# A change to a kernel

A Trainium2 kernel in raw Bass. Each change is traced through the code before it is run; then its result is given, and at the end why.

## The inputs

From the reference program:

~~~python
D_MODEL = 1024
BATCH = 1
SEQ = 256
DEPTH = 2
MEM_LEN = 256
N_BRANCHES = 4
MIX_WIDTH = D_MODEL // N_BRANCHES
HEAD_DIM = 64
MIX_HEADS = MIX_WIDTH // HEAD_DIM
NSA_CMP_LEN = 32
NSA_CMP_STRIDE = 16
NSA_SLC_LEN = 64
NSA_TOP_N = 8
NSA_WINDOW = 512
Q_BLOCK = 128
FORCE_BONUS = 1e4
N_BUCKETS = 32
MAX_DISTANCE = 128
RET_CHUNK = 128
ROPE_BASE = 10000.0
RET_NORM_EPS = 1e-5
RWKV_DECAY_LORA = 32
RWKV_AAA_LORA = 32
RWKV_GATE_LORA = 64
RWKV_GN_EPS = 64e-5
RWKV_SIZES = (MIX_WIDTH, MIX_WIDTH, MIX_WIDTH, RWKV_DECAY_LORA, RWKV_AAA_LORA, RWKV_GATE_LORA)
RWKV_COLS = sum(RWKV_SIZES)
CONV_WIDTH = 3
XA_HEADS = 4
XA_HEAD_DIM = D_MODEL // XA_HEADS
D_FF = 4 * D_MODEL
IN_SIZES = (MIX_WIDTH, 6 * HEAD_DIM, 3 * MIX_HEADS, 4 * MIX_WIDTH, RWKV_COLS, 3 * MIX_WIDTH, N_BRANCHES * D_MODEL)
IN_COLS = sum(IN_SIZES)
RMS_EPS = 1e-6
NEG_INF = -1e30
DEPTH_2 = 1
D_MIX = D_MODEL
SB_HEAD_DIM = 64
D_SB = D_MIX // 2
SB_HEADS = D_SB // SB_HEAD_DIM
BLOCK_Q = 128
LRU_BLOCKS = 4
def setup_inputs(seed=0):
    out = dict(first_inputs(seed))
    for name, value in second_inputs(seed + 1).items():
        if name != "x":
            out[name + "_2"] = value
    return out
def setup_inputs(seed=0):
    import zlib
    import numpy as np
    out = dict(_drawn_inputs(seed))
    spreads = {}
    factors = {'nsa_cmp_pe': 4.692,
     'ret_norm_g': 5.121,
     'rwkv_w2': 3.081,
     'rwkv_a0': 2.768,
     'rwkv_k_k': 5.525,
     'rwkv_k_a': 4.495,
     'rwkv_ln_g': 5.468,
     'rwkv_ln_b': 5.367,
     'ln_xa_pre': 2.763,
     'ln_xa_post': 2.814,
     'ln_mlp_pre': 2.766,
     'ln_mlp_post': 2.922,
     'q_norm_g_2': 8.0,
     'k_norm_g_2': 6.375,
     'lru_conv_b_2': 6.573,
     'lru_wa_2': 2.692,
     'lru_ba_2': 22.869,
     'lru_bx_2': 8.0,
     'conf_dw_b_2': 5.305,
     'conf_ln_g_2': 4.628,
     'conf_ln_b_2': 64.0,
     'conf_pw_b_2': 6.47,
     'norm2_g_2': 4.125}
    for name, (base, spread) in spreads.items():
        noise = np.random.default_rng([zlib.crc32(name.encode()), seed]).standard_normal(out[name].shape)
        drawn = base * np.exp(spread * noise) if base else spread * noise
        out[name] = jnp.asarray(drawn.astype(out[name].dtype))
    for name, factor in factors.items():
        out[name] = (out[name] * factor).astype(out[name].dtype)
    return out
~~~

## The kernel

This version passes the check below. Parts that the changes do not touch are left out, as marked.

~~~python
import collections
import itertools
import math
from contextlib import ExitStack
import numpy as np
import concourse.bass as bass
from concourse import mybir
F32 = mybir.dt.float32
FR = mybir.dt.float32r
ALU = mybir.AluOpType
ACT = mybir.ActivationFunctionType
AX = mybir.AxisListType
MUL, ADD, SUB, MAX = ALU.mult, ALU.add, ALU.subtract, ALU.max
# ... lines 14 to 36 left out
PAR2_COLS = Cols([("qg", 1), ("kg", 1), ("cw", 8), ("cb", 2),
                   ("wa", 256), ("wx", 256), ("ba", 2), ("bx", 2), ("lam", 2), ("db", 2),
                   ("lng", 2), ("lnb", 2), ("pw", 512), ("pb", 2), ("og", 8), ("rt", 288)])
GAINS = ("ln_mix_post", "ln_xa_post", "ln_mlp_post", "ln_mix_pre", "ln_mem", "ln_xa_pre", "ln_mlp_pre")
def shape_constants():
# ... lines 42 to 92 left out
    for nm, v in (("eps6", 1e-6), ("eps5", 1e-5), ("eps64", 64e-5), ("tiny", 1e-36)):
        put(nm, np.full((128, 1), v, np.float32))
# ... lines 95 to 140 left out
class Seq:
    def __init__(self, eng=None):
        self.e, self.seen = eng, {}
    def wait_ge(self, sem, value):
        if value > self.seen.get(sem.name, 0):
            self.seen[sem.name] = value
            if self.e is not None:
                self.e.wait_ge(sem, value)
    def matmul(self, o, a, b, start, stop, skip_group_check=False):
        return Nothing() if self.e is None else self.e.matmul(o, a, b, start=start, stop=stop,
                                                              skip_group_check=skip_group_check)
    def transpose(self, o, a, ident):
        return Nothing() if self.e is None else self.e.transpose(o, a, ident)
    def activation(self, o, a, f, bias=0.0, scale=1.0, accum_out=None):
        if self.e is None:
            return Nothing()
        if accum_out is None:
            return self.e.activation(o, a, f, bias=bias, scale=scale)
        return self.e.activation(o, a, f, bias=bias, scale=scale, accum_out=accum_out)
    def tensor_tensor(self, o, a, b, op):
        return Nothing() if self.e is None else self.e.tensor_tensor(o, a, b, op)
    def tensor_scalar(self, o, a, s1, s2, op0, op1=None):
        if self.e is None:
            return Nothing()
        if op1 is None:
            return self.e.tensor_scalar(o, a, s1, None, op0)
        return self.e.tensor_scalar(o, a, s1, s2, op0, op1)
    def scalar_tensor_tensor(self, o, a, s, b, op0, op1):
        return Nothing() if self.e is None else self.e.scalar_tensor_tensor(out=o, in0=a, scalar=s, in1=b,
                                                                            op0=op0, op1=op1)
    def tensor_tensor_scan(self, o, a, b, s, op0, op1):
        return Nothing() if self.e is None else self.e.tensor_tensor_scan(o, a, b, s, op0, op1)
    def tensor_copy(self, o, a):
        return Nothing() if self.e is None else self.e.tensor_copy(o, a)
    def tensor_reduce(self, o, a, op):
        return Nothing() if self.e is None else self.e.tensor_reduce(o, a, AX.X, op)
    def reciprocal(self, o, a):
        return Nothing() if self.e is None else self.e.reciprocal(o, a)
    def memset(self, o, v):
        return Nothing() if self.e is None else self.e.memset(o, v)
    def dma_start(self, o, a):
        return Nothing() if self.e is None else self.e.dma_start(o, a)
# ... lines 183 to 201 left out
        b, before = self.take(name)
# ... lines 203 to 210 left out
def build(nc, W, CW, CS, CO, PR, PR2, GB, x_in, mem_in, out, scratch, bias_d, gate_d):
    ctx = ExitStack()
    with ctx:
# ... lines 214 to 218 left out
        X = sb("resid", 2048)
# ... lines 220 to 235 left out
        psum = ctx.enter_context(nc.psum_tensor("psum", [128, 8, 512], F32))
        def sem(name):
            return ctx.enter_context(nc.semaphore(name))
        s_pe, s_act, s_dve, s_pool = sem("tensor_done"), sem("scalar_done"), sem("vector_done"), sem("pool_done")
# ... lines 240 to 245 left out
        P, A, V, G = Count(s_pe), Count(s_act), Count(s_dve), Count(s_pool)
        engines = (P, A, V, G)
        banks = collections.defaultdict(int)
# ... lines 249 to 264 left out
        Xv = X[:, :].rearrange("p (t d) -> p t d", t=2)
        hTv, axv = pair8(ht), pair8(ax)
# ... lines 267 to 269 left out
        def half(b, q=None):
            v = psum[:, b, :].rearrange("p (q n) -> p q n", q=2)
            return v if q is None else v[:, q, :]
# ... lines 273 to 278 left out
        def rows_of(e):
            return slice(64 * e, 64 * e + 64)
# ... lines 281 to 296 left out
        def norm_place():
            n = Place()
            n.junk, n.rs, n.xn = al(1024), al(8), al(2, 1024)
# ... lines 300 to 303 left out
        for l in range(2):
# ... lines 305 to 369 left out
            L.mem, L.junk, L.rs, L.tmp, L.rs2 = al(2, 1024), al(1024), al(8), al(1024), al(8)
            L.nxa = Place()
            L.nxa.junk, L.nxa.rs, L.nxa.xn = L.junk, L.rs2, L.mem
            L.nmem = L.nxa
            L.gb = al(1024)
# ... lines 375 to 380 left out
            L.rl, L.sq = al(2, 256), al(2, 256)
            L.gb2, L.rs3, L.tmp3 = al(1024), al(8), al(1024)
# ... lines 383 to 390 left out
        b2.rec = [al(2, 256) for _ in range(5)] + [al(2, 8), al(4)]
        b2.cnf = [al(2, 256), al(2, 256), al(1, 256)]
        b2.q = [b2.rec[3], b2.rec[4]]
        b2.sq, b2.rb = b2.rec[1], b2.rec[2]
# ... lines 395 to 407 left out
        mo.n2.junk = al(1024)
        mo.n2.rs = al(8)
# ... lines 410 to 463 left out
        def tensor(pe, branch):
# ... lines 465 to 497 left out
            def proj(rhs, *name):
# ... lines 499 to 501 left out
                for q in range(n):
                    cs = slice(128 * q, 128 * q + 128)
# ... lines 504 to 507 left out
            def proj_rows(rhs, *name):
# ... lines 509 to 511 left out
                for t in range(2):
                    ts = slice(128 * t, 128 * t + 128)
# ... lines 514 to 532 left out
            def tok_out(lhs, *name, between=None, ready=None):
# ... lines 534 to 536 left out
                def part(u, j, i, t, ks=range(4)):
                    ts = slice(128 * t, 128 * t + 128)
# ... lines 539 to 561 left out
            def rows_part(rhs, i, *name):
                u, wh, wl = unit()
                for t in range(2):
                    if i == 0:
                        bank(*name, t, keep=True)
                    ts = slice(128 * t, 128 * t + 128)
# ... lines 568 to 576 left out
            def filler(l):
                todo = fill_list()
                def fill(n=1):
                    for _ in range(n):
                        what = todo.pop(0)
                        if what[0] == "v":
                            proj_rows(hTv, *what, l)
                        else:
                            proj(hTv, *what, l)
                return fill
            pe.wait_ge(s_const, 16)
            for l in range(2):
# ... lines 589 to 596 left out
                if l == 0:
                    warm(4)
                    pe.wait_ge(s_dve, V["mix", l])
                    proj(hTv, "kcks", l)
# ... lines 601 to 606 left out
                if l:
                    pe.wait_ge(s_dve, V["mix", l])
                    proj(hTv, "kcks", l)
                proj(hTv, "q", l)
                proj(hTv, "kw", l)
                if l == 0:
                    warm(4)
                proj_rows(hTv, "vg", l)
# ... lines 615 to 677 left out
                for nm, rws in (("w2", slice(0, 32)), ("a2", slice(32, 64)), ("g2", slice(64, 128))):
# ... lines 679 to 691 left out
                for j in range(2):
                    two = [bank("att", 2 * j + e, l) for e in range(2)]
                    pe.wait_ge(s_dve, V["rk", l])
                    for c, o in ((0, slice(0, 256)), (128, slice(256, 384))):
# ... lines 696 to 720 left out
                def within(n):
                    two = pair("M", n, l)
                    for i, (nm, c) in enumerate(M_PAIRS[n]):
                        lt = L.bP if nm[1] == "b" else L.kP
                        rt = L.aP if nm[0] == "a" else L.rP
                        cs = slice(128 * c, 128 * c + 128)
                        for j in range(2):
                            o = slice(256 * i + 128 * j, 256 * i + 128 * j + 128)
                            for e in range(2):
                                es = rows_of(e)
                                ins = mm(psum[:, two[e], o], [(lt[es, j, cs], rt[es, j, cs])])
# ... lines 732 to 812 left out
                for j in range(2):
                    js = slice(128 * j, 128 * j + 128)
                    ins = mm(psum[:, b, js], [(L.tm["b"][:, 0, js], L.Ub[:, js]), (L.tm["k"][:, 0, js], L.tm["v"][:, 0, js])])
# ... lines 816 to 830 left out
                for m in BRANCHES:
                    u, wh, wl = unit()
                    for jj in range(4):
                        b = bank("merge", m, jj, l)
                        pe.wait_ge(s_dve, V["oT", m, l])
                        for q in range(2):
                            cs = slice(256 * jj + 128 * q, 256 * jj + 128 * q + 128)
# ... lines 838 to 842 left out
                tok_out(hTv, "mixout", l, between=lambda: norm(L.mem, "mem", l), ready=("merged", l))
# ... lines 844 to 850 left out
                for g in range(4):
                    proj(hTv, "qx", g, l)
# ... lines 853 to 881 left out
                tok_out(hTv, "xout", l, ready=("ox", l))
                norm(L.nxa.xn, "mlp", l, idle=12)
                P.mark("mlp start", l)
                pe.wait_ge(s_dve, V["mlp", l])
                acc = {(t, j): bank("mlpout", l, t, j, keep=True) for t in range(2) for j in range(2)}
                def up(g):
                    for i in (0, 2):
                        proj(hTv, "up", g, i, l)
                def down(g):
                    two = {}
                    for t, j in ((0, 0), (0, 1), (1, 0), (1, 1)) if g == 7 else ((0, 0), (1, 0), (0, 1), (1, 1)):
# ... lines 893 to 896 left out
                        ts = slice(128 * t, 128 * t + 128)
# ... lines 898 to 900 left out
                        ins.then_inc(s_pe, P("mlpout", l, t, j))
# ... lines 902 to 922 left out
            def scores(hg):
# ... lines 924 to 926 left out
                for c, o in ((0, slice(0, 256)), (128, slice(256, 384))):
# ... lines 928 to 970 left out
            for i in (0, 2):
                proj(hTv, "bq", i)
                if i:
                    keys_var(0)
                proj(hTv, "bk", i)
                pe.wait_ge(s_dve, V["qsq", i])
                stats(b2.sq, "qvar", i)
            proj(hTv, "cvl")
            keys_var(2)
            proj(hTv, "cgt")
            rows_part(hTv, 0, "vv")
            scores(0)
            scores(1)
            rows_part(hTv, 1, "vv")
            scores(2)
            proj(hTv, "zx")
            sums(0)
            sums(1)
            proj(hTv, "xg")
            taps(0)
            pe.wait_ge(s_dve, V["xr"])
            for nm in ("wa", "wx"):
                b = bank(nm)
                for j in range(2):
                    ins = mm(half(b, j), [(R(nm)[:, 128 * j:128 * j + 128], b2.rec[0][:, j, :])])
# ... lines 996 to 1006 left out
            group_norm(1, 2, b2.rec[3])
# ... lines 1008 to 1031 left out
            rt = R("rt").rearrange("p (k n) -> p k n", k=8)
            b = bank("logits")
            for t in range(2):
                pe.wait_ge(s_act, A["hf", t])
                pe.wait_ge(s_dve, V["hf", t])
                ins = mm(psum[:, b, 64 * t:64 * t + 36], [(mo.hf[:, k, 128 * t:128 * t + 128], rt[:, k, :]) for k in range(8)])
# ... lines 1038 to 1049 left out
            def few():
# ... lines 1051 to 1101 left out
                def scatter(e):
                    pe.wait_ge(s_act, A["SE", e])
                    pe.wait_ge(s_act, A["YE", e])
                    for t in range(2):
                        for j in range(2):
                            js = slice(64 * j, 64 * j + 64)
                            ins = pe.matmul(psum[:, 2 * t + j, :], mo.SE[e % 3][js, t, :], mo.YE[e % 2][js, :], e == 0, e == 31)
# ... lines 1109 to 1144 left out
            def many():
                def expert_in(e):
                    four = [weights() for _ in range(4)]
                    for n, nm in enumerate(("dg", "du")):
                        for i in (0, 2):
                            b = bank(nm, e, i)
                            for q in range(2):
                                cs = slice(128 * (i + q), 128 * (i + q) + 128)
# ... lines 1153 to 1157 left out
                def expert_out(e):
                    for j in range(2):
                        u, w = weights()
                        for t in range(2):
                            ts = slice(128 * t, 128 * t + 128)
# ... lines 1163 to 1174 left out
        def scalar(ac, branch):
            now = {"unit": 0, "split": 0}
            def act(o, a, f, *name, bias=0.0, scale=1.0, acc=None, after=True):
                if after:
                    ac.wait_ge(s_act, A.n)
                ac.activation(o, a, f, bias, scale, acc).then_inc(s_act, A(*name))
            def copy(o, a, *name):
                act(o, a, ACT.Copy, *name)
            def gone(*name):
                freed[name] = (A, A.n)
            def unit():
                u = now["unit"]
                now["unit"] = u + 1
                while now["split"] <= min(u + LOOK, n_units - 1):
                    upper()
            def upper():
                v = now["split"]
                now["split"] = v + 1
                if whole(v):
                    return
                ac.wait_ge(s_w[slot_at[v]], landed[v])
                if before(v) >= 0:
                    ac.wait_ge(s_pe, P["unit", before(v)])
                act(parts(v)[0], raw(v), ACT.Copy, "hi", v, after=False)
            def norm(src, n, t, *name, after=None):
                for j in range(2):
                    if after:
                        ac.wait_ge(s_dve, V[(*after, "x", t, j)])
                    act(n.junk[:, 512 * j:512 * j + 512], src[:, t, 512 * j:512 * j + 512], ACT.Square, *name, "sq", t, j,
                        acc=n.rs[:, 2 * t + j:2 * t + j + 1], after=False)
                ac.wait_ge(s_dve, V[(*name, "ms", t)])
                act(n.rs[:, 6 + t:7 + t], n.rs[:, 2 * t + 1:2 * t + 2], ACT.Sqrt, *name, "rt", t, bias=n.rs[:, 4 + t:5 + t],
                    scale=1.0 / 1024)
            def norm_cut(dst, t, *name):
                for j in range(2):
# ... lines 1210 to 1219 stand in the diff
                    scale=1.0 / 1024)
            def root(o, eps, scale, *name):
                ac.wait_ge(s_pe, P[name])
                act(o, half(banks[name]), ACT.Sqrt, *name, bias=C(eps), scale=scale)
                gone(*name)
            def inverse_root(o, eps, scale, *name):
                ac.wait_ge(s_pe, P[name])
                act(o, half(banks[name]), ACT.Ln, *name, "log", bias=C(eps), scale=scale, after=False)
                gone(*name)
                act(o, o, ACT.Exp, *name, scale=-0.5)
            ac.dma_start(Xv, x_in.rearrange("b (t p) d -> p (b t) d", t=2)).then_inc(s_x, 16)
            ac.dma_start(cst[:, :], CS).then_inc(s_const, 16)
            ac.dma_start(par[:, :], PR).then_inc(s_par, 16)
            ac.dma_start(arena[:, 0:896], CO[:, 0:896]).then_inc(s_once, 16)
            ac.wait_ge(s_x, 16)
            for l in range(2):
                L = layers[l]
                if l == 0:
                    for t in range(2):
                        norm(Xv, L.nmix, t, "mix", l)
                    upper()
                    ac.wait_ge(s_const, 16)
                    ac.wait_ge(s_par, 16)
                    ac.wait_ge(s_once, 16)
                    ac.wait_ge(s_pe, P["rowb"])
                    copy(m0.rowb[0:4, :], psum[0:4, banks["rowb",], :], "rowb")
                    gone("rowb")
                    for t in range(2):
                        norm_cut(hTv, t, "mix", l)
                    for _ in range(LOOK):
                        upper()
                    ac.wait_ge(s_bias, 16)
# ... lines 1252 to 1348 left out
                for nm, dst, o in (("w2", L.lw, 0), ("a2", L.aa, 2), ("g2", L.gg, None)):
                    ac.wait_ge(s_pe, P[nm, l])
                    if o is None:
                        copy(dst, half(banks[nm, l]), nm, l)
                    else:
                        for j in range(2):
                            act(dst[:, j, :], half(banks[nm, l], j), ACT.Tanh, nm, l, scale=0.5, bias=L.hb[:, o + j:o + j + 1])
# ... lines 1356 to 1393 left out
                def take(dst, *name):
                    ac.wait_ge(s_pe, P[(*name, l)])
                    v = psum[:, banks[(*name, l)], 0:256]
                    copy(dst, v if name[0] != "y" else v.rearrange("p (a n) -> p a n", a=2), *name, l)
                    gone(*name, l)
                take(L.Rb, "R", 0)
                fill()
                take(L.Ub, "Ub", 0)
                fill()
                take(L.yT[:, :, 0:128], "y", 0)
                fill()
                take(L.Rb, "R", 1)
                fill()
                take(L.Ub, "Ub", 1)
                fill()
                take(L.yT[:, :, 128:256], "y", 1)
                fill()
                fill()
                unit()
                ac.wait_ge(s_dve, V["ysq", l])
                inverse_root(L.yrb, "eps64", 1.0 / 64, "yvar", l)
                ac.wait_ge(s_dve, V["yout", l])
                copy(oT[2][0], L.t1, "oT2", l)
                ac.wait_ge(s_pe, P["mix end", l])
                for m in range(3):
                    unit()
                for jj in range(4):
                    js = slice(2 * jj, 2 * jj + 2)
                    ac.wait_ge(s_dve, V["sum", jj, l])
                    act(hTv[0][:, js, :], L.Gt[:, 8 * BRANCHES[0] + 2 * jj:8 * BRANCHES[0] + 2 * jj + 2, :], ACT.Copy, "merged", jj, l,
                        scale=0.5)
                unit()
                unit()
                ac.wait_ge(s_mem, 16 * (l + 1))
                for t in range(2):
                    norm(L.mem, L.nmem, t, "mem", l)
# ... lines 1430 to 1439 stand in the diff
                    copy(L.kx[:, 2 * g:2 * g + 2, :], half(banks["kx", g, l]), "kx", g, l)
                    gone("kx", g, l)
                ac.wait_ge(s_dve, V["merged", 3, l])
                norm(Xv, L.nxa, 1, "xa", l, after=("mixout", l))
                for g in range(KEYS):
                    keys(g)
                for t in range(2):
                    norm_cut(hTv, t, "xa", l)
                for g in range(KEYS, 4):
                    keys(g)
                for g in range(4):
                    unit()
                    ac.wait_ge(s_pe, P["qx", g, l])
                    copy(L.qx[:, 2 * g:2 * g + 2, :], half(banks["qx", g, l]), "qx", g, l)
                    gone("qx", g, l)
                for t in range(2):
                    for hp in range(2):
                        i = 4 * t + 2 * hp
                        ac.wait_ge(s_dve, V["sxmax", t, hp, l])
                        for e in range(2):
                            act(L.pr[:, i + e, :], half(banks["sx", t, hp, l], e), ACT.Exp, "sxexp", l, bias=L.f[:, i + e, 1:2],
                                scale=1.0 / 16, acc=L.f[:, i + e, 2:3])
                        gone("sx", t, hp, l)
                def values(j):
                    for t in range(2):
                        key = ("vx", j, l, t)
                        ac.wait_ge(s_pe, P[key])
                        copy(L.vx[:, t, 512 * j:512 * j + 512], psum[:, banks[key], :], *key)
                        gone(*key)
                unit()
                unit()
                values(0)
                unit()
                for mc in range(2):
                    for h in range(4):
                        key = ("pxT", mc, h, l)
                        ac.wait_ge(s_pe, P[key])
                        copy(L.pxT[:, 4 * mc + h, :], psum[:, banks[key], 0:256], *key)
                        gone(*key)
                unit()
                values(1)
                for h in range(4):
                    ac.wait_ge(s_pe, P["ox", h, l])
# ... lines 1483 to 1491 stand in the diff
                unit()
                ac.wait_ge(s_pe, P["mlp start", l])
                ac.wait_ge(s_dve, V["mlp", l])
                def up(g):
                    for i in (0, 2):
                        unit()
                        ac.wait_ge(s_pe, P["up", g, i, l])
                        if g or i:
                            ac.wait_ge(s_dve, V["hh", g if i else g - 1, 0 if i else 2, l])
                        act(L.rl, half(banks["up", g, i, l]), ACT.Relu, "up", g, i, l)
                        gone("up", g, i, l)
                        ac.wait_ge(s_dve, V["sq", g, i, l])
                        if g >= 2:
                            ac.wait_ge(s_pe, P["down", g - 2, l])
                        copy(hh[g % 2][0][:, i:i + 2, :], L.sq, "hh", g, i, l)
                up(0)
                for g in range(8):
                    if g < 7:
                        up(g + 1)
                        unit()
# ... lines 1512 to 1520 stand in the diff
                unit()
            ac.wait_ge(s_pe, P["b2 start"])
            ac.wait_ge(s_dve, V["b2 start"])
            ac.wait_ge(s_par2, 16)
            xr, t1, t2, t3, aL, sm, hbv = b2.rec
            cu, ct1, ct2 = b2.cnf
            def keeps(hg):
                zs, sp_ = b2.st[hg % 3]
                ac.wait_ge(s_dve, V["zs", hg])
                act(sp_, zs, ACT.Abs, "abs", hg)
                act(sp_, sp_, ACT.Exp, "keep exp", hg, scale=-1.0)
                act(sp_, sp_, ACT.Ln, "keep", hg, bias=C("ones")[:, 0:1])
            def weights(hg):
                wt = b2.st[hg % 3][0]
                ac.wait_ge(s_dve, V["logw", hg])
                act(wt, wt, ACT.Exp, "wts", hg)
            def take_ya(hg):
                ac.wait_ge(s_pe, P["ya", hg])
                copy(b2.yc[0][:, hg, :], psum[:, banks["ya", hg], 0:256], "ya", hg)
                gone("ya", hg)
            def group_root(i, n, rn):
                ac.wait_ge(s_pe, P["gn", i])
                ac.wait_ge(s_dve, V["gnsq", i])
                act(rn[:, 0, :], psum[:, banks["gn", i], 0:256], ACT.Sqrt, "gn", i, bias=C("eps6"), scale=1.0 / (128 * n))
                gone("gn", i)
            def group_cut(i, n):
                q = (0, 4, 6)[i]
                ac.wait_ge(s_dve, V["gnout", i])
                copy(axv[0][:, q:q + n, :], b2.yc[i], "ynorm", i)
            def keys_root(i):
                ac.wait_ge(s_pe, P["kvar", i])
                act(flat(b2.rk[:, i // 2]), psum[:, banks["kvar", i], 0:8], ACT.Sqrt, "rk", i, bias=C("eps6"), scale=1.0 / 64)
# ... lines 1553 to 1598 left out
            for nm, dst, o in (("wa", t1, 0), ("wx", t2, 2)):
                ac.wait_ge(s_pe, P[nm])
                for j in range(2):
                    act(dst[:, j, :], half(banks[nm,], j), ACT.Tanh, nm, scale=0.5, bias=hbv[:, o + j:o + j + 1])
# ... lines 1603 to 1636 left out
            for t in range(2):
                norm(Xv, mo.n2, t, "n2", after=("bout",))
# ... lines 1639 to 1650 left out
            def store(*name):
                ac.wait_ge(s_dve, V[name])
                ac.dma_start(out.rearrange("b (t p) d -> p (b t) d", t=2), Xv).then_inc(s_out, 16)
                ac.wait_ge(s_out, 16)
            def few():
# ... lines 1656 to 1684 left out
                for t in range(2):
                    ac.wait_ge(s_dve, V["few", t])
                    ac.dma_start(out[0, 128 * t:128 * t + 128, :], Xv[:, t, :]).then_inc(s_out, 16)
# ... lines 1688 to 1697 left out
        def vector(ve, branch):
            now = {"unit": 0, "split": 0}
            def tt(o, a, b, op, *name, after=True):
                if after:
                    ve.wait_ge(s_dve, V.n)
                ve.tensor_tensor(o, a, b, op).then_inc(s_dve, V(*name))
            def ts(o, a, s1, s2, op0, op1, *name, after=True):
                if after:
                    ve.wait_ge(s_dve, V.n)
                ve.tensor_scalar(o, a, s1, s2, op0, op1).then_inc(s_dve, V(*name))
            def stt(o, a, s, b, op0, op1, *name, after=True):
                if after:
                    ve.wait_ge(s_dve, V.n)
                ve.scalar_tensor_tensor(o, a, s, b, op0, op1).then_inc(s_dve, V(*name))
            def copy(o, a, *name):
                ve.wait_ge(s_dve, V.n)
                ve.tensor_copy(o, a).then_inc(s_dve, V(*name))
# ... lines 1715 to 1717 left out
            def rec(o, a, *name):
                ve.wait_ge(s_dve, V.n)
                ve.reciprocal(o, a).then_inc(s_dve, V(*name))
            def mset(o, v, *name):
                ve.wait_ge(s_dve, V.n)
                ve.memset(o, v).then_inc(s_dve, V(*name))
            def scan(o, a, b, *name):
                ve.wait_ge(s_dve, V.n)
                ve.tensor_tensor_scan(o, a, b, 0.0, MUL, ADD).then_inc(s_dve, V(*name))
            def gone(*name):
                freed[name] = (V, V.n)
            def lower(dst, src, *name):
                tt(dst[1], src, dst[0].bitcast(F32), SUB, *name)
            def unit():
                u = now["unit"]
                now["unit"] = u + 1
                while now["split"] <= min(u + LOOK, n_units - 1):
                    lower_part()
            def lower_part():
                v = now["split"]
                now["split"] = v + 1
                if whole(v):
                    return
                hi, lo = parts(v)
                ve.wait_ge(s_act, A["hi", v])
                tt(lo, raw(v), hi.bitcast(F32), SUB, "lo", v, after=False)
            def norm(src, n, t, *name):
                ve.wait_ge(s_act, A[(*name, "sq", t, 0)])
                ts(n.rs[:, 4 + t:5 + t], n.rs[:, 2 * t:2 * t + 1], 1.0 / 1024, 1e-6, MUL, ADD, *name, "ms", t)
                ve.wait_ge(s_act, A[(*name, "rt", t)])
                rec(n.rs[:, 6 + t:7 + t], n.rs[:, 6 + t:7 + t])
                ve.wait_ge(s_gain, 16 * (gain_of["".join(map(str, name))] + 1))
                for j in range(2):
# ... lines 1751 to 1776 stand in the diff
            for l in range(2):
                L = layers[l]
                if l == 0:
                    for t in range(2):
                        norm(Xv, L.nmix, t, "mix", l)
                    lower_part()
                    ve.wait_ge(s_const, 16)
                    ve.wait_ge(s_par, 16)
                    ve.wait_ge(s_once, 16)
                    for t in range(2):
                        norm_cut(hTv, t, "mix", l)
                    for _ in range(LOOK):
                        lower_part()
                    for h in range(4):
                        ve.wait_ge(s_pe, P["bias", h])
                        tt(m0.bm[:, h, :], psum[:, banks["bias", h], 0:384], m0.causal, ADD, "bias")
                        gone("bias", h)
                    ve.wait_ge(s_bias, 16)
                V.mark("norm end", l)
                ve.wait_ge(s_pe, P["norm end", l])
                todo = fill_list()
                def fill(n=1):
                    for _ in range(n):
                        kind, *i = todo.pop(0)
                        unit()
                        if kind == "g":
                            ve.wait_ge(s_act, A["g", l])
                            stt(L.gs, L.gth, 1.0, half(banks["g", l]), ADD, MUL, "gs", l)
                            gone("g", l)
                        elif kind == "u":
                            mset(L.u[:, :, 0:2], 0.0)
                            ve.wait_ge(s_pe, P["u", l])
# ... lines 1809 to 1817 left out
                for e in range(2):
                    es = slice(64 * e, 64 * e + 64)
# ... lines 1820 to 1829 left out
                def scores(br):
                    for t in range(2):
# ... lines 1832 to 1836 left out
                        for hp in range(2):
                            hs = slice(2 * hp, 2 * hp + 2)
                            ve.wait_ge(s_hank, 48 + 16 * l)
                            stt(Sp[:, hs, :], across(two)[:, :, 256 * hp:256 * hp + nk], 0.125, L.bm[:, hs, mo_:mo_ + nk],
# ... lines 1841 to 1846 left out
                def shares(br):
                    for t in range(2):
                        Sp, f = L.S[br, t]
                        ve.wait_ge(s_act, A["sexp", br, t, l])
                        rec(f[:, :, 3:4], f[:, :, 2:3])
# ... lines 1852 to 1865 left out
                for e in range(2):
                    stt(by_row(Sv)[:, e], psum[:, two[e], 0:128].rearrange("p (a n) -> p a n", n=32)[:, :, 0:15], 0.125,
# ... lines 1868 to 1874 left out
                rec(st[:, :, 1:2], st[:, :, 1:2])
                for t in range(2):
                    ts4 = slice(4 * t, 4 * t + 4)
                    stt(st[:, ts4, 1:2], gtv[:, t, :, 0:1], C("rowf")[:, t:t + 1], st[:, ts4, 1:2], MUL, MUL)
# ... lines 1879 to 1884 left out
                for i in (6, 2, 3, 0, 1, 4, 5):
                    stt(L.zf[:, i, :], L.zf[:, i, :], R(f"mu{l}")[:, i:i + 1], L.zr[:, i, 1:257], MUL, ADD, "zf", l)
# ... lines 1887 to 1926 left out
                stt(L.k2, L.t1, 1.0, L.k, ADD, MUL)
# ... lines 1928 to 1932 left out
                stt(L.kk, L.t2, 1e12, L.kk, ALU.min, MUL)
# ... lines 1934 to 1945 left out
                stt(L.rcen, half(banks["rmean", l]), -1.0 / 64, L.ro, MUL, ADD)
# ... lines 1947 to 1955 left out
                stt(L.aP.rearrange(f4, c=2), L.kk.rearrange(f4, c=2), -1.0, L.Eq, MUL, MUL, "aP", l)
# ... lines 1957 to 1995 left out
                for i in range(1, 7):
# ... lines 1997 to 2010 left out
                    if i == 2:
                        cv, xt = R(f"conv{l}"), L.conv
                        for j in range(2):
                            ts(xt[:, j, :], L.u[:, j, 0:256], cv[:, j:j + 1], None, MUL, None)
                            for k in (1, 2):
                                stt(xt[:, j, :], L.u[:, j, k:k + 256], cv[:, 2 * k + j:2 * k + j + 1], xt[:, j, :], MUL, ADD)
# ... lines 2017 to 2022 left out
                for j in range(2):
                    stt(L.Ms[:, j, :], psum[:, banks["Ms", l], 128 * j:128 * j + 128], L.midv[:, j, 0, 4:5], C("bones"), MUL, MUL)
# ... lines 2025 to 2029 left out
                stt(L.t1, half(banks["ymean", l]), -1.0 / 64, L.yT, MUL, ADD)
# ... lines 2031 to 2033 left out
                def merge(m, jj):
# ... lines 2035 to 2037 left out
                    stt(gsl, gsl, 1.0, half(banks["merge", m, jj, l]), ADD, MUL, "merge", m, jj, l, after=False)
# ... lines 2039 to 2061 left out
                def low(jj):
                    js = slice(2 * jj, 2 * jj + 2)
                    ve.wait_ge(s_act, A["merged", jj, l])
                    stt(hTv[1][:, js, :], first[:, js, :], 0.5, hTv[0][:, js, :].bitcast(F32), MUL, SUB, "merged", jj, l, after=False)
                for jj in range(4):
                    js = slice(2 * jj, 2 * jj + 2)
                    merge(BRANCHES[3], jj)
                    ve.wait_ge(s_pool, G["sum", BRANCHES[2], jj, l])
                    tt(first[:, js, :], first[:, js, :], L.Gt[:, 8 * BRANCHES[3] + 2 * jj:8 * BRANCHES[3] + 2 * jj + 2, :], ADD,
# ... lines 2071 to 2077 left out
                    norm(L.mem, L.nmem, t, "mem", l)
                for t in range(2):
                    norm_cut(axv, t, "mem", l)
                unit()
                post(L.gb, 3 * l + 1, L.rs, L.tmp, 0, "mixout", l)
                norm(Xv, L.nxa, 0, "xa", l)
                unit()
                post(L.gb, 3 * l + 1, L.rs, L.tmp, 1, "mixout", l)
                norm(Xv, L.nxa, 1, "xa", l)
                for g in range(KEYS):
                    unit()
                for t in range(2):
                    norm_cut(hTv, t, "xa", l)
                for g in range(KEYS, 8):
                    unit()
                for t in range(2):
                    for hp in range(2):
                        i = 4 * t + 2 * hp
                        ve.wait_ge(s_pe, P["sx", t, hp, l])
                        red(L.f[:, i:i + 2, 0:1], half(banks["sx", t, hp, l]), MAX)
                        ts(L.f[:, i:i + 2, 1:2], L.f[:, i:i + 2, 0:1], -1.0 / 16, None, MUL, None, "sxmax", t, hp, l)
                unit()
                ve.wait_ge(s_act, A["sxexp", l])
                rec(L.f[:, :, 3:4], L.f[:, :, 2:3])
                tt(L.pr, L.pr, wide(L.f[:, :, 3:4], 256), MUL, "px", l)
                for g in range(1, 4):
                    unit()
                for h in range(4):
                    ve.wait_ge(s_act, A["ox", h, l])
                    lower(tuple(x[:, 2 * h:2 * h + 2, :] for x in hTv), half(banks["ox", h, l]), "ox", h, l)
                    gone("ox", h, l)
                for _ in range(3):
                    unit()
# ... lines 2111 to 2118 stand in the diff
                def up(g):
                    for i in (0, 2):
                        unit()
                        ve.wait_ge(s_act, A["up", g, i, l])
                        tt(L.sq, L.rl, L.rl, MUL, "sq", g, i, l)
                        ve.wait_ge(s_act, A["hh", g, i, l])
                        lower(tuple(x[:, i:i + 2, :] for x in hh[g % 2]), L.sq, "hh", g, i, l)
                up(0)
                for g in range(8):
                    if g < 7:
                        up(g + 1)
                        unit()
                        unit()
                unit()
                n, name = (layers[1].nmix, ("mix", 1)) if l == 0 else (b2.n1, ("n1",))
# ... lines 2134 to 2141 stand in the diff
            ve.wait_ge(s_pe, P["b2 start"])
            ve.wait_ge(s_par2, 16)
            xr, t1, t2, t3, aL, sm, hbv = b2.rec
            cu, ct1, ct2 = b2.cnf
            lam = R("lam").unsqueeze(2)
            def logits(hg):
                zs = b2.st[hg % 3][0]
                if hg >= 3:
                    ve.wait_ge(s_pe, P["ya", hg - 3])
                ve.wait_ge(s_pe, P["z", hg])
                for e in range(2):
                    b = banks["z", hg, e]
                    for t, c0, c1 in ((0, 0, 256), (1, 256, 384)):
                        c = 2 * (hg % 2) + e
                        stt(zs[:, e, c0:c1], psum[:, b, c0:c1], b2.rk[:, hg // 2, t, c:c + 1], b2.never[:, c0:c1], MUL, ADD,
                            "zs", hg)
                    gone("z", hg, e)
            def log_keep(hg):
                zs, lk = b2.st[hg % 3]
                ve.wait_ge(s_act, A["keep", hg])
                stt(lk, zs, 0.0, lk, MAX, ADD, "lk", hg)
            def log_weight(hg):
                zs = b2.st[hg % 3][0]
                for e in range(2):
                    ve.wait_ge(s_pe, P["cum", hg, e])
                    tt(zs[:, e, :], zs[:, e, :], psum[:, banks["cum", hg, e], 0:384], SUB)
                    gone("cum", hg, e)
                ts(zs, zs, 0.0, None, ALU.min, None, "logw", hg)
            def group_norm(i, n, rn):
                ve.wait_ge(s_act, A["gn", i])
                rec(rn[:, 0, :], rn[:, 0, :])
                q = (0, 4, 6)[i]
                for j in range(n):
                    stt(b2.yc[i][:, j, :], b2.yc[i][:, j, :], R("og")[:, q + j:q + j + 1], rn[:, 0, :], MUL, MUL, "gnout", i)
# ... lines 2176 to 2182 left out
            stt(b2.qg[:, 0:1], R("qg"), 0.125, R("kg"), MUL, MUL)
# ... lines 2184 to 2187 left out
            stt(sm[:, :, 0:1], lam, -1.0, lam, MUL, ALU.min, "sm0")
            for i in (0, 2):
                unit()
                ve.wait_ge(s_act, A["bq", i])
                tt(b2.sq, b2.q[i // 2], b2.q[i // 2], MUL, "qsq", i)
# ... lines 2193 to 2198 left out
                rec(b2.rb, b2.rb)
                stt(b2.zq[:, i:i + 2, :], b2.q[i // 2], b2.qg[:, 0:1], b2.rb, MUL, MUL, "zq", i // 2)
            unit()
            ve.wait_ge(s_act, A["rk", 2])
            rec(b2.rk, b2.rk)
            unit()
            ve.wait_ge(s_act, A["cgt"])
            stt(b2.zu[:, :, 30:286], ct1, 1.0, cu, ADD, MUL)
# ... lines 2207 to 2216 left out
            for j in range(2):
                ts(xr[:, j, :], b2.zx[:, j, 0:256], R("cw")[:, j:j + 1], R("cb")[:, j:j + 1], MUL, ADD)
                for k in range(1, 4):
                    stt(xr[:, j, :], b2.zx[:, j, k:k + 256], R("cw")[:, 2 * k + j:2 * k + j + 1], xr[:, j, :], MUL, ADD, "xr")
# ... lines 2221 to 2228 left out
            rec(sm[:, :, 3:4], sm[:, :, 3:4])
            tt(sm[:, :, 4:5], sm[:, :, 4:5], sm[:, :, 3:4], MUL)
            tt(sm[:, :, 2:3], sm[:, :, 2:3], sm[:, :, 4:5], ADD)
            stt(sm[:, :, 5:6], lam, 0.0, sm[:, :, 2:3], ALU.min, SUB)
# ... lines 2233 to 2237 left out
            stt(t2, t2, 1.0, xr, ADD, MUL)
# ... lines 2239 to 2241 left out
            stt(t1, t1, 1.0, t3, ADD, MUL, "uvar")
# ... lines 2243 to 2247 left out
            stt(t2, t2, 0.5, t1, MUL, MUL)
# ... lines 2249 to 2251 left out
            stt(t3, t3, 1.0, b2.xg, ADD, MUL)
            stt(b2.yc[1], t3, 0.5, xr, MUL, MUL)
# ... lines 2254 to 2260 left out
            stt(cu, psum[:, banks["cmean",], 0:256].unsqueeze(1).broadcast_to([128, 2, 256]), -1.0 / 256, cu, MUL, ADD)
# ... lines 2262 to 2267 left out
            rec(ct2[:, 0, :], ct2[:, 0, :])
# ... lines 2269 to 2273 left out
            stt(ct1, ct1, 1.0, cu, ADD, MUL)
# ... lines 2275 to 2286 left out
            for t in range(2):
                for j in range(2):
                    js = slice(512 * j, 512 * j + 512)
                    ve.wait_ge(s_pe, P["bout", t, j])
                    tt(Xv[:, t, js], Xv[:, t, js], psum[:, banks["bout", t, j], :], ADD, "bout", "x", t, j, after=False)
                    gone("bout", t, j)
                norm(Xv, mo.n2, t, "n2")
# ... lines 2294 to 2314 left out
            stt(l3, oh1, -2e30, l3, MUL, ADD)
# ... lines 2316 to 2321 left out
            rec(col(1), col(1))
            ve.wait_ge(s_act, A["fine"])
            ts(col(5), col(4), 1.0, None, ADD, None)
            rec(col(5), col(5))
            stt(col(5), col(5), 0.5, col(1), MUL, MUL)
# ... lines 2327 to 2338 left out
            def few():
# ... lines 2340 to 2351 left out
                stt(mo.gp[:, :, :, 1], gw, 2.0, mo.gp[:, :, :, 0].bitcast(F32), MUL, SUB, "gp")
# ... lines 2353 to 2360 left out
                for t in range(2):
                    ve.wait_ge(s_pe, P["moe", t])
                    for j in range(2):
                        js = slice(512 * j, 512 * j + 512)
                        tt(Xv[:, t, js], Xv[:, t, js], psum[:, 2 * t + j, :], ADD, "few", t, after=False)
            def many():
                def expert_in(e):
                    for i in (0, 2):
                        ve.wait_ge(s_act, A["dg", e, i])
                        stt(mo.dsg[:, i:i + 2, :], mo.dsg[:, i:i + 2, :], 1.0, half(banks["dg", e, i]), ADD, MUL)
# ... lines 2371 to 2376 left out
                def expert_out(e):
                    for j in range(2):
                        for t in range(2):
                            xs = Xv[:, t, 512 * j:512 * j + 512]
                            ve.wait_ge(s_pe, P["dd", e, j, t])
                            stt(xs, psum[:, banks["dd", e, j, t], :], gw[:, t, e:e + 1], xs, MUL, ADD, "many")
# ... lines 2383 to 2389 left out
        def pool(gp, branch):
# ... lines 2391 to 2393 left out
            def post(dst, i):
                gp.dma_start(dst[:, 0:1024], GB[i:i + 1, :].broadcast_to([128, 1024])).then_inc(s_post, 16)
# ... lines 2396 to 2413 left out
            for l in range(2):
# ... lines 2415 to 2441 left out
                for m in BRANCHES[1:3]:
                    for jj in range(4):
                        js = slice(2 * jj, 2 * jj + 2)
                        gp.wait_ge(s_dve, V["merge", m, jj, l])
                        gp.wait_ge(s_pool, G.n)
                        gp.tensor_tensor(first[:, js, :], first[:, js, :], L.Gt[:, 8 * m + 2 * jj:8 * m + 2 * jj + 2, :],
# ... lines 2448 to 2450 left out
                post(L.gb, 7 * l)
                gp.wait_ge(s_dve, V["xa", l, "xn", 1, 1])
                gain(f"mlp{l}")
                gp.wait_ge(s_dve, V["mixout", l, "x", 1, 1])
                post(L.gb, 7 * l + 1)
                gp.wait_ge(s_dve, V["mlp", l, "xn", 1, 1])
                gain("mix1" if l == 0 else "n1")
                gp.wait_ge(s_pe, P["mlp start", l])
                gp.wait_ge(s_act, A["mlp", l, "hi", 1, 1])
                gp.wait_ge(s_dve, V["mlp", l])
                if l:
                    gp.dma_start(par2, PR2).then_inc(s_par2, 16)
                post(L.gb2, 7 * l + 2)
# ... lines 2464 to 2470 left out
        def sync(sp, branch):
            def load(u):
# ... lines 2473 to 2475 left out
                if had is not None and whole(had):
                    sp.wait_ge(s_pe, P["unit", had])
                elif had is not None:
# ... lines 2479 to 2501 left out
        def fork(q, counts, few, many, states):
# ... lines 2503 to 2515 left out
            if q.e is None:
# ... lines 2517 to 2552 left out
def pack_params(i):
# ... lines 2554 to 2589 left out
    rt = np.concatenate([i["router_coarse_2"][0], i["router_fine_2"][0]], 1)
    put("rt", rt.reshape(8, 128, 36).transpose(1, 0, 2))
    return c1, c2
def pack_weights(i):
# ... lines 2594 to 2602 left out
    def halves(w, n):
# ... lines 2604 to 2606 left out
    for l in range(2):
# ... lines 2608 to 2616 left out
        halves(i["xa_wkv"][l][:, :1024], 2)
        halves(i["xa_wq"][l], 2)
# ... lines 2619 to 2621 left out
        halves(w1, 1)
        for g in range(8):
            if g < 7:
                halves(w1[:, 512 * g + 512:], 1)
# ... lines 2626 to 2670 left out
~~~

## The check

Each version is built for the chip and then run in the instruction-level simulator with its race detector on. The run must end, and the outputs must be finite and agree with the reference within bounds. A version can fail by a data race, a semaphore race, a deadlock, NaN or inf, wrong values, a read of memory that it has not written, or a refusal by the build. The simulator fills memory that was never written with NaN and refuses most reads of bytes that still belong to an earlier tile.

## Change 1, to the kernel above

~~~diff
--- before.py
+++ after.py
@@ -1210,10 +1210,10 @@
                     ac.wait_ge(s_pe, P[(*name, t, j)])
                     act(dst[0][:, 4 * j:4 * j + 4, 128 * t:128 * t + 128], heads4(banks[(*name, t, j)]), ACT.Copy,
                         *name, "hi", t, j, after=False)
-            def post(rs, tmp, t, *name):
+            def post(rs, junk, t, *name):
                 for j in range(2):
                     ac.wait_ge(s_pe, P[(*name, t, j)])
-                    act(tmp[:, 512 * j:512 * j + 512], psum[:, banks[(*name, t, j)], :], ACT.Square, *name, "sq", t, j,
+                    act(junk[:, 512 * j:512 * j + 512], psum[:, banks[(*name, t, j)], :], ACT.Square, *name, "sq", t, j,
                         acc=rs[:, 2 * t + j:2 * t + j + 1])
                 ac.wait_ge(s_dve, V[(*name, "ms", t)])
                 act(rs[:, 6 + t:7 + t], rs[:, 2 * t + 1:2 * t + 2], ACT.Sqrt, *name, "rt", t, bias=rs[:, 4 + t:5 + t],
@@ -1430,10 +1430,10 @@
                 for t in range(2):
                     norm_cut(axv, t, "mem", l)
                 unit()
-                post(L.rs, L.tmp, 0, "mixout", l)
+                post(L.rs, L.junk, 0, "mixout", l)
                 norm(Xv, L.nxa, 0, "xa", l, after=("mixout", l))
                 unit()
-                post(L.rs, L.tmp, 1, "mixout", l)
+                post(L.rs, L.junk, 1, "mixout", l)
                 def keys(g):
                     unit()
                     ac.wait_ge(s_pe, P["kx", g, l])
@@ -1483,9 +1483,9 @@
                     copy(hTv[0][:, 2 * h:2 * h + 2, :], half(banks["ox", h, l]), "ox", h, l)
                 for _ in range(3):
                     unit()
-                post(L.rs, L.tmp, 0, "xout", l)
+                post(L.rs, L.junk, 0, "xout", l)
                 norm(Xv, L.nxa, 0, "mlp", l, after=("xout", l))
-                post(L.rs, L.tmp, 1, "xout", l)
+                post(L.rs, L.junk, 1, "xout", l)
                 norm_cut(hTv, 0, "mlp", l)
                 norm(Xv, L.nxa, 1, "mlp", l, after=("xout", l))
                 norm_cut(hTv, 1, "mlp", l)
@@ -1512,9 +1512,9 @@
                         unit()
                 unit()
                 n, name = (layers[1].nmix, ("mix", 1)) if l == 0 else (b2.n1, ("n1",))
-                post(L.rs3, L.tmp3, 0, "mlpout", l)
+                post(L.rs3, n.junk, 0, "mlpout", l)
                 norm(Xv, n, 0, *name, after=("mlpout", l))
-                post(L.rs3, L.tmp3, 1, "mlpout", l)
+                post(L.rs3, n.junk, 1, "mlpout", l)
                 norm_cut(hTv, 0, *name)
                 norm(Xv, n, 1, *name, after=("mlpout", l))
                 norm_cut(hTv, 1, *name)
@@ -1751,26 +1751,28 @@
                     js = slice(512 * j, 512 * j + 512)
                     stt(n.xn[:, t, js], src[:, t, js], n.rs[:, 6 + t:7 + t], gn[:, js], MUL, MUL, *name, "xn", t, j,
                         after=j == 0)
-            def norm_cut(dst, t, *name, full=None):
-                for j in range(2):
+            def norm_cut(dst, t, *name, halves=(0, 1)):
+                for j in halves:
                     sl = (slice(None), slice(4 * j, 4 * j + 4), slice(128 * t, 128 * t + 128))
                     pv = heads4(banks[(*name, t, j)])
                     ve.wait_ge(s_act, A[(*name, "hi", t, j)])
-                    if full is not None:
-                        copy(full[sl], pv)
                     tt(dst[1][sl], pv, dst[0][sl].bitcast(F32), SUB, *name, after=False)
                     gone(*name, t, j)
             def post(gb, n, rs, tmp, t, *name):
-                ve.wait_ge(s_act, A[(*name, "sq", t, 0)])
-                ts(rs[:, 4 + t:5 + t], rs[:, 2 * t:2 * t + 1], 1.0 / 1024, 1e-6, MUL, ADD, *name, "ms", t)
-                ve.wait_ge(s_act, A[(*name, "rt", t)])
-                rec(rs[:, 6 + t:7 + t], rs[:, 6 + t:7 + t])
                 ve.wait_ge(s_post, 16 * n)
                 for j in range(2):
                     js = slice(512 * j, 512 * j + 512)
-                    stt(tmp[:, js], psum[:, banks[(*name, t, j)], :], rs[:, 6 + t:7 + t], gb[:, js], MUL, MUL)
+                    ve.wait_ge(s_pe, P[(*name, t, j)])
+                    tt(tmp[:, js], psum[:, banks[(*name, t, j)], :], gb[:, js], MUL, after=j == 0)
+                    if j == 0:
+                        ve.wait_ge(s_act, A[(*name, "sq", t, 0)])
+                        ts(rs[:, 4 + t:5 + t], rs[:, 2 * t:2 * t + 1], 1.0 / 1024, 1e-6, MUL, ADD, *name, "ms", t)
+                ve.wait_ge(s_act, A[(*name, "rt", t)])
+                rec(rs[:, 6 + t:7 + t], rs[:, 6 + t:7 + t])
+                for j in range(2):
+                    js = slice(512 * j, 512 * j + 512)
+                    stt(Xv[:, t, js], tmp[:, js], rs[:, 6 + t:7 + t], Xv[:, t, js], MUL, ADD, *name, "x", t, j, after=j == 0)
                     gone(*name, t, j)
-                    tt(Xv[:, t, js], Xv[:, t, js], tmp[:, js], ADD, *name, "x", t, j)
             def wide(ap, n):
                 return ap.broadcast_to([128, ap.shape[1], n])
             ve.wait_ge(s_x, 16)
@@ -2111,8 +2113,9 @@
                 post(L.gb, 3 * l + 2, L.rs, L.tmp, 0, "xout", l)
                 norm(Xv, L.nxa, 0, "mlp", l)
                 post(L.gb, 3 * l + 2, L.rs, L.tmp, 1, "xout", l)
-                norm_cut(hTv, 0, "mlp", l)
+                norm_cut(hTv, 0, "mlp", l, halves=(0,))
                 norm(Xv, L.nxa, 1, "mlp", l)
+                norm_cut(hTv, 0, "mlp", l, halves=(1,))
                 norm_cut(hTv, 1, "mlp", l)
                 unit()
                 ve.wait_ge(s_pe, P["mlp start", l])
@@ -2134,8 +2137,9 @@
                 post(L.gb2, 3 * l + 3, L.rs3, L.tmp3, 0, "mlpout", l)
                 norm(Xv, n, 0, *name)
                 post(L.gb2, 3 * l + 3, L.rs3, L.tmp3, 1, "mlpout", l)
-                norm_cut(hTv, 0, *name)
+                norm_cut(hTv, 0, *name, halves=(0,))
                 norm(Xv, n, 1, *name)
+                norm_cut(hTv, 0, *name, halves=(1,))
                 norm_cut(hTv, 1, *name)
                 unit()
             V.mark("b2 start")
~~~

### Trace

1. The diff, hunk by hunk.
 - Scalar `post`: its square output parameter becomes `junk`.
 - Scalar calls for `mixout` and `xout`: the output moves from `L.tmp` to `L.junk`.
 - Scalar call for `mlpout`: the output moves from `L.tmp3` to `n.junk`, which is `layers[1].nmix.junk` or `b2.n1.junk`.
 - Vector `norm_cut`: it gains `halves` and loses `full`.
 - Vector `post`: PSUM times gain goes to `tmp` first, gated by `s_pe`. Then the root and reciprocal follow, and one `stt` updates `Xv`.
 - Vector calls for `mlp` and for `mix 1`/`n1`: half 1 of the t=0 cut moves after `norm(Xv, ..., 1, ...)`.

2. `L.junk`: who else owns those bytes? `L.nxa.junk` is `L.junk`, and `L.nmem = L.nxa`, so scalar `norm(L.mem, L.nmem, ...)` has already written it before `mixout`. The `post` squares use the default `after=True`, so each waits for `A.n`. The `norm` squares of `xa` and `mlp` use `after=False`, but each follows a `"rt"` activation that waited for all earlier `s_act` increments. For t=0 the chain is post squares, rt, norm squares, rt, post squares. No scalar write to `junk` meets an unfinished one, and no instruction reads `junk`.

3. `n.junk` at `mlpout`: it was first written after `V["mlpout", l, "x", 0, 0]`, and is now written after `P["mlpout", l, 0, 0]`. Could it overlay live MLP data? In the earlier code `norm` for t=0 wrote it while `gb2`, `rs3` and `tmp3` still served t=1, so those do not overlap it. `down(7)` goes (0,0), (0,1), (1,0), (1,1), so `hh[1]` was live then too. The last uses of `L.rl` and `L.sq` precede the final `"hh"` low parts, which the group-7 matmuls consume. The placement lines are left out, but the uses that can be seen are ordered by that P value.

4. Same-engine order in vector `post`, t=0. `tt` j=0 waits for `V.n`, so old readers of `tmp` are finished. `ts` waits again and is marked `"ms"`. `tt` j=1 has `after=False` and writes the other 512 columns. `rec` waits for `V.n`, covering both products. `stt` j=0 waits for `rec`; `stt` j=1 touches disjoint columns and needs only completed values. The Trainium skill's warning about stale same-engine reads is met by these waits.

5. Arithmetic: the old result was `Xv + psum * r * g`; the new one is `(tmp * r) + Xv` with `tmp = psum * g`. The operand order in `stt(o, a, s, b, op0, op1)` matches MUL, ADD. Every operand starts at partition 0, and only one tensor input of `tt` lies in PSUM. Only rounding differs.

6. Could the earlier `s_post` wait close a cycle? The gain DMA for `7*l` precedes its user. That for `7*l + 1` waits for `V["mixout", l, "x", 1, 1]`, which lies before `xout`. That for `7*l + 2` waits for `V["mlp", l]`. The counts 16(3l+1), 16(3l+2), 16(3l+3) are 16, 32, 48 and then 64, 80, 96. None needs the `"ms"` of the same post. Gain reads end before `"x", 1, 1`, so the reload of `gb` is ordered.

7. Could the split `norm_cut` deadlock? Scalar finishes `norm_cut` 0 from transposes of t=0, then runs `norm` 1. Vector cuts (0,0), runs `norm` 1, and cuts (0,1). Vector `norm` 1 needs the scalar squares, which need `V[..., "x", 1, j]`, already issued, and t=0 transposes. Tensor transposes of t=1 need `xn` 1 anyway, so a bank held until cut (0,1) adds no backward edge. The last `tt` of `norm_cut` 1 still carries the final `V[name]`.

8. Bank release: `gone(*name, t, j)` now follows the `stt`. Its V value lies after the PSUM `tt` and after the wait for `A[..., "rt", t]`, which follows both scalar squares. A later matmul into the bank cannot overtake either reader. The removed `full` has no user in the printed calls.

9. Are the two readers of one bank ordered with each other? Scalar runs `ac.wait_ge(s_pe, P[(*name, t, j)])` and then Square from `psum[:, banks[(*name, t, j)], :]`. Vector now runs `ve.wait_ge(s_pe, P[(*name, t, j)])` and then `tt(tmp[:, js], psum[:, banks[(*name, t, j)], :], ...)`. Before, every PSUM read by vector `post` came after `ve.wait_ge(s_act, A[(*name, "rt", t)])`, behind both squares.
 - t=0, j=0 of `mixout`: the same P value releases both engines into all 512 columns of one bank on 128 partitions. Vector's other waits are `s_post` and its own `V.n`; neither names the square.
 - j=1: vector has waited for `A["sq", t, 0]` only, and reads bank (t,1) while scalar's second square may read it.
 - t=1, `xout`, and `mlpout` in both layers repeat this pattern.

10. Does a read against a read matter? The Trainium skill's page on PSUM says two engines in the same bank and quadrant at once raise `PSUM_COLLISION`, ScalarE read with VectorE read included, and that readers mostly get wrong data. It asks for a semaphore guard by bank and quadrant. In the printed code of the kernel before the change, bank sharing between these engines is sequenced: `norm_cut` waits for `"hi"`, `sx` waits for `"sxmax"`, and `ox` waits for `A["ox"]`. Here that guard was removed. Whether the detector reports a read pair is not settled by the printed text, though the overlap itself is unguarded.

11. Weighing: buffers, counts, arithmetic and progress all close. What remains is the unordered pair of ScalarE and VectorE reads of bank (t, j) in `post`, first reached in `mixout` of layer 0. Both sides start on the same increment, so overlap is likely on any schedule. The forecast is a PSUM bank conflict, with real doubt over whether reads alone are reported.

Verdict before the run: it fails with a data race (chance of passing: 45 in 100).

### Result

The version failed with a data race.

~~~text
PsumBankConflict: PSUM bank conflict (core 0): DVE READ(psum) and the earlier Activation READ(psum) both use PSUM bank 4, partitions 0-31, and nothing orders them: the earlier instruction is Activation instruction #179 and engine DVE is only synchronized with Activation instructions through #178.
Prior Instruction I-1688 : ACT Activation wait:S[scalar_done]>=174 out=[dt.float32@arena_set+14336:[[17632, 128], [1, 512]], dt.float32@arena_set+15360:[[17632, 128], [1, 1]]] in=[dt.float32@psum_set+2048:[[4096, 128], [1, 512]], 0, 1, 0] func=ActivationFunctionType.Square  update:S[scalar_done]++1
Current Instruction I-18438 : DVE TensorTensor wait:S[vector_done]>=277 out=[dt.float32@arena_set+15368:[[17632, 128], [1, 512]]] in=[dt.float32@psum_set+2048:[[4096, 128], [1, 512]], dt.float32@arena_set+16400:[[17632, 128], [1, 512]]] op=AluOpType.mult  update:S[vector_done]++1
~~~

## Trying a fix

Step 9 found it: the DVE TensorTensor (`vector_done>=277`) and Activation #179, the Square, both read PSUM bank 4, while DVE is synchronized only through #178. Each product must wait for its own half's square; the shared `post` then covers `mixout`, `xout` and `mlpout`.

~~~diff
--- before.py
+++ after.py
@@ -1763,8 +1763,7 @@
                 for j in range(2):
                     js = slice(512 * j, 512 * j + 512)
-                    ve.wait_ge(s_pe, P[(*name, t, j)])
+                    ve.wait_ge(s_act, A[(*name, "sq", t, j)])
                     tt(tmp[:, js], psum[:, banks[(*name, t, j)], :], gb[:, js], MUL, after=j == 0)
                     if j == 0:
-                        ve.wait_ge(s_act, A[(*name, "sq", t, 0)])
                         ts(rs[:, 4 + t:5 + t], rs[:, 2 * t:2 * t + 1], 1.0 / 1024, 1e-6, MUL, ADD, *name, "ms", t)
                 ve.wait_ge(s_act, A[(*name, "rt", t)])
~~~

Each square waits for the matmul, so waiting for `A[(*name, "sq", t, j)]` orders the product after both. No cycle arises: neither square needs `"ms"`, and `"ms"` still needs only the square of half 0. The product remains ahead of the reciprocal. No count or space changes. The remaining risk is a fault hidden so far, such as an overlap of `n.junk` in the omitted placement or the split `norm_cut`; that risk looks small. Chance of passing: 85 in 100.

The patched version passed the check.

The pass shows that the three `post` uses are ordered and that no second fault stood behind the first in the simulator; the patched version was not run on a chip. It cures the fault. It gives up only the overlap of each product with the square of its own half: the products still precede the reciprocal. The split `norm_cut` and the move to `n.junk` passed with the rest; neither was run on its own.

## Why change 1 failed

The rule comes from the Trainium skill's page on PSUM: two engines may not access one bank and quadrant at once, reads included. Before the change, `ve.wait_ge(s_act, A[(*name, "rt", t)])` stood in front of both PSUM reads of vector `post`, and that root follows both squares. On a chip, overlapping reads raise `PSUM_COLLISION` and mostly return wrong data.

The trace in hindsight. The forecast was right, at a 45 in 100 chance of passing. Steps 9 and 10 decided it and hold: one found the unordered pair, the other supplied the rule. The open doubt of step 10, whether the detector reports a read pair, is settled by the message: a READ against a READ is reported.

Steps 3 and 7 rested partly on left-out lines: the placements behind `n.junk` and the tensor-side transposes. The failing run did not test them; the patched version keeps both edits and passed.

To carry over. When a change moves one engine's access to a PSUM bank ahead of a wait on another engine, check that some wait still orders it with the other engine's accesses to the same bank and quadrant, because even two reads there conflict.
